# A change to a kernel

A Trainium2 kernel in Tile. Each change is traced through the code before it is run; then its result is given, and at the end why.

## The inputs

From the reference program:

~~~python
D_MODEL = 2048
BATCH = 1
SEQ = 256
DEPTH = 1
ATTN_HEADS = 8
HEAD_DIM = 128
ATTN_WIDTH = ATTN_HEADS * HEAD_DIM
CONV_WIDTH = D_MODEL // 2
CONV_K = 3
MOBA_BLOCK = 256
MOBA_TOP_K = 3
QUERY_CHUNK = 64
D_FF = 4 * D_MODEL
PLE_DIM = 256
RMS_EPS = 1e-6
IN_SIZES = (ATTN_WIDTH, ATTN_WIDTH, ATTN_WIDTH, CONV_WIDTH, CONV_WIDTH, CONV_WIDTH, D_MODEL, D_MODEL)
IN_COLS = sum(IN_SIZES)
kernel_name = 'hybrid_moba_shortconv_block'
_drawn_inputs = setup_inputs
def setup_inputs(seed: int = 0) -> dict:
    key = jax.random.key(seed)
    ks = jax.random.split(key, 16)
    f32 = jnp.float32
    def nrm(k, shape, scale):
        return jax.random.normal(k, shape, f32) * scale
    def gain(k, shape):
        return 1.0 + 0.05 * jax.random.normal(k, shape, f32)
    return {
        'x': nrm(ks[0], (BATCH, SEQ, D_MODEL), 1.0),
        'p': nrm(ks[1], (DEPTH, BATCH, SEQ, PLE_DIM), 1.0),
        'g_mix': gain(ks[2], (DEPTH, D_MODEL)),
        'w_in': nrm(ks[3], (DEPTH, D_MODEL, IN_COLS), D_MODEL ** -0.5),
        'g_q': gain(ks[4], (DEPTH, HEAD_DIM)),
        'g_k': gain(ks[5], (DEPTH, HEAD_DIM)),
        'w_conv': nrm(ks[6], (DEPTH, CONV_K, CONV_WIDTH), CONV_K ** -0.5),
        'w_attn_out': nrm(ks[7], (DEPTH, ATTN_WIDTH, D_MODEL), ATTN_WIDTH ** -0.5),
        'w_conv_out': nrm(ks[8], (DEPTH, CONV_WIDTH, D_MODEL), CONV_WIDTH ** -0.5),
        'w_o': nrm(ks[9], (DEPTH, D_MODEL, D_MODEL), D_MODEL ** -0.5),
        'g_mlp': gain(ks[10], (DEPTH, D_MODEL)),
        'w_up': nrm(ks[11], (DEPTH, D_MODEL, D_FF), D_MODEL ** -0.5),
        'w_down': nrm(ks[12], (DEPTH, D_FF, D_MODEL), D_FF ** -0.5),
        'g_ple': gain(ks[13], (DEPTH, D_MODEL)),
        'w_ple_gate': nrm(ks[14], (DEPTH, D_MODEL, D_MODEL), D_MODEL ** -0.5),
        'w_ple_proj': nrm(ks[15], (DEPTH, PLE_DIM, D_MODEL), PLE_DIM ** -0.5),
    }
def setup_inputs(seed=0):
    import zlib
    import numpy as np
    out = dict(_drawn_inputs(seed))
    spreads = {}
    factors = {'g_q': 8.0, 'g_k': 8.0, 'g_ple': 23.076}
    for name, (base, spread) in spreads.items():
        noise = np.random.default_rng([zlib.crc32(name.encode()), seed]).standard_normal(out[name].shape)
        drawn = base * np.exp(spread * noise) if base else spread * noise
        out[name] = __import__('jax').numpy.asarray(drawn.astype(out[name].dtype))
    for name, factor in factors.items():
        out[name] = (out[name] * factor).astype(out[name].dtype)
    return out
~~~

## The kernel

This version passes the check below.

~~~python
from contextlib import ExitStack
import concourse.bass as bass
import concourse.tile as tile
from concourse import mybir
from concourse.masks import make_causal_mask, make_identity
from concourse._compat import with_exitstack
F32 = mybir.dt.float32
F32R = mybir.dt.float32r
AF = mybir.ActivationFunctionType
ALU = mybir.AluOpType
AX = mybir.AxisListType
PSUM = bass.MemoryType.PSUM
N_SLOT = 41
N_PART = 8
P = 128
S = 256
D = 2048
NT = S // P
HEADS = 8
HD = 128
CW = 512
KU = 4
UNIT = 2048
HALF = UNIT // 2
EPS = 1e-6
SCALE = HD ** -0.5
MASKED = -3.0e38
G_MIX, G_MLP, G_PLE, G_Q, G_K, W_CONV = 0, 16, 32, 48, 49, 50
N_VEC = W_CONV + 24
@with_exitstack
def hybrid_block_kernel(ctx: ExitStack, tc: tile.TileContext, ins: dict, out: bass.AP):
    nc = tc.nc
    const = ctx.enter_context(tc.tile_pool(name="const", bufs=1))
    wp = ctx.enter_context(tc.tile_pool(name="wp", bufs=N_PART))
    bp = ctx.enter_context(tc.tile_pool(name="bp", bufs=N_SLOT))
    sm = ctx.enter_context(tc.tile_pool(name="sm", bufs=2))
    pp = ctx.enter_context(tc.tile_pool(name="pp", bufs=1, space=PSUM))
    dram = ctx.enter_context(tc.tile_pool(name="dram", bufs=1, space=bass.MemoryType.DRAM))
    def slot(shape, dtype, name):
        return bp.tile(shape, dtype, tag="slot", name=name)
    banks = {"acc": [0, 1, 2, 3, 4, 5], "tr": [6, 7]}
    def psum(kind, shape, name):
        i = banks[kind].pop(0)
        banks[kind].append(i)
        return pp.tile(shape, F32, tag=f"b{i}", name=name)
    def bank(name):
        return psum("acc", [P, CW], name)
    ordered = [False]
    def inorder(ins):
        return tc.keep_in_program_order(ins) if ordered[0] else ins
    def act(*args, **kw):
        return inorder(nc.scalar.activation(*args, **kw))
    def mm(*args, **kw):
        return inorder(nc.tensor.matmul(*args, **kw))
    def load(*args):
        return inorder(nc.sync.dma_start(*args))
    class vec_ops:
        def __getattr__(self, name):
            return lambda *args, **kw: inorder(getattr(nc.vector, name)(*args, **kw))
    dve = vec_ops()
    vec = const.tile([P, N_VEC], F32, name="vec")
    nc.scalar.dma_start(vec, ins["vec"])
    half = const.tile([P, 8], F32, name="half")
    dve.memset(half, -0.5)
    warm = const.tile([P, 8], F32, name="warm")
    act(warm, half, AF.Copy)
    ident = const.tile([P, P], F32, name="ident")
    make_identity(nc, ident)
    ones = const.tile([P, P], F32, name="ones")
    nc.gpsimd.memset(ones, 1.0)
    mask = const.tile([P, 3, P], F32, name="mask")
    make_causal_mask(nc, mask[:, 0, :], MASKED)
    nc.gpsimd.memset(mask[:, 1, :], 0.0)
    make_causal_mask(nc, mask[:, 2, :], MASKED)
    def col(i):
        return vec[:, i:i + 1]
    def rsqrt_mean(dst, sumsq, n, k):
        dve.tensor_scalar(dst, sumsq, 1.0 / n, EPS, op0=ALU.mult, op1=ALU.add)
        nc.gpsimd.tensor_tensor(dst, dst, half[:, :k], op=ALU.pow)
    def high(hi, src):
        act(hi, src, AF.Copy)
    def low(lo, src, hi):
        dve.tensor_sub(lo, src, hi.bitcast(F32))
    def split(hi, lo, src, gain=None):
        if gain is None:
            act(hi, src, AF.Copy)
            dve.tensor_sub(lo, src, hi.bitcast(F32))
        else:
            act(hi, src, AF.Copy, scale=gain)
            dve.scalar_tensor_tensor(lo, src, gain, hi.bitcast(F32), op0=ALU.mult, op1=ALU.subtract)
    def xsplit(xs, k, src, gain=None, room=None):
        x = slot([P, 2, S], F32R, "x") if room is None else room
        split(x[:, 0, :], x[:, 1, :], src, gain)
        xs[k] = x
    pending = []
    def run_pending(n):
        for _ in range(min(n, len(pending))):
            pending.pop(0)()
    def split_half(raw, step=HALF, between=None):
        hi = wp.tile([P, HALF], F32R, tag="hi", name="w_hi")
        lo = wp.tile([P, HALF], F32R, tag="lo", name="w_lo")
        for i in range(0, HALF, step):
            if between:
                between(i // step)
            split(hi[:, i:i + step], lo[:, i:i + step], raw[:, i:i + step])
        return hi, lo
    def load_unit(w):
        raw = wp.tile([P, UNIT], F32, tag="raw", name="raw", bufs=4)
        load(raw, w)
        return [split_half(raw[:, h * HALF:(h + 1) * HALF]) for h in range(2)]
    def load_half(w):
        raw = wp.tile([P, HALF], F32, tag="raw", name="raw", bufs=4)
        load(raw, w)
        return split_half(raw)
    def load_rows(w):
        raw = wp.tile([P, UNIT], F32, tag="raw", name="raw", bufs=4)
        load(raw.rearrange("p (n f) -> p n f", n=4), w.rearrange("n p f -> p n f"))
        src = raw.rearrange("p (n k m) -> p k n m", n=4, k=KU)
        halves = []
        for h in range(2):
            hi = wp.tile([P, HALF], F32R, tag="hi", name="w_hi")
            lo = wp.tile([P, HALF], F32R, tag="lo", name="w_lo")
            view = [t.rearrange("p (k n m) -> p k n m", n=4, k=2) for t in (hi, lo)]
            for j in range(2):
                split(view[0][:, j], view[1][:, j], src[:, 2 * h + j])
            halves.append((hi, lo))
        return halves
    def rows(units, xs, name, pops=1):
        nu = len(units)
        ps = [bank(f"ps_{name}_{t}") for t in range(NT)]
        for u, unit in enumerate(units):
            wt = unit()
            for j in range(KU):
                k = KU * u + j
                hi, lo = (p[:, (j % 2) * CW:(j % 2 + 1) * CW] for p in wt[j // 2])
                for t in range(NT):
                    xh, xl = (xs[k][:, i, t * P:(t + 1) * P] for i in range(2))
                    mm(ps[t], xh, hi, start=k == 0, stop=False)
                    mm(ps[t], xh, lo, start=False, stop=False)
                    mm(ps[t], xl, hi, start=False, stop=k == KU * nu - 1)
            run_pending(pops)
        return ps
    def qkv(c, loader=load_unit):
        return [lambda u=u: loader(ins["w_qkv"][c, u]) for u in range(4)]
    def tiles(wname, n, us=range(4)):
        w = ins[wname]
        return [lambda u=u: load_rows(w[n:n + 4, :, u * CW:(u + 1) * CW]) for u in us]
    def tile_of(wt, part, i):
        return wt[i // 8][part][:, (i % 8) * P:(i % 8 + 1) * P]
    def cols(wt, xs, name, at=0, nk=16, flush=None, ps=None):
        ps = bank(f"ps_{name}") if ps is None else ps
        def high(k):
            mm(ps, tile_of(wt, 0, at + k), xs[k].rearrange("p a s -> p (a s)"), start=k == 0, stop=k == nk - 1)
        for k in range(nk - 1):
            if k == flush:
                run_pending(len(pending))
            high(k)
        for k in range(nk):
            mm(ps[:, S:], tile_of(wt, 1, at + k), xs[k][:, 0, :], start=False, stop=False)
        high(nk - 1)
        return ps
    def summed(wt, xs, name, at=0, nk=16):
        ps = bank(f"ps_{name}")
        for k in range(nk):
            for part, i in ((0, 0), (0, 1), (1, 0)):
                mm(ps[:, :S], tile_of(wt, part, at + k), xs[k][:, i, :], start=(k, part, i) == (0, 0, 0), stop=k == nk - 1 and part == 1)
        return ps
    def total(dst, ps):
        act(dst, ps[:, S:], AF.Copy)
        dve.tensor_add(dst, ps[:, :S], dst)
    def temp(name):
        return sm.tile([P, S], F32, tag="temp", name=name, bufs=10)
    def square_sum(ss, i, src):
        if i == 0:
            act(ss, src, AF.Square)
        else:
            sq = sm.tile([P, 2, S], F32, tag="sq", name="sq", bufs=1)
            act(sq, src, AF.Square)
            dve.tensor_add(ss, ss, sq)
    def rstd_columns(ss, name):
        ps = psum("tr", [P, NT], f"ps_ss_{name}")
        for t in range(NT):
            for i in range(2):
                mm(ps[:, t:t + 1], ss[:, i, t * P:(t + 1) * P], ones[:, 0:1], start=i == 0, stop=i == 1)
        rstd = const.tile([P, NT], F32, name=f"rstd_{name}")
        rsqrt_mean(rstd, ps, D, NT)
        return rstd
    def rstd_rows(rstd, name):
        diag = slot([P, NT, P], F32, f"diag_{name}")
        for t in range(NT):
            dve.tensor_scalar_mul(diag[:, t, :], ident, rstd[:, t:t + 1])
        ps = psum("tr", [P, S], f"ps_rstd_{name}")
        mm(ps, ones, diag.rearrange("p t s -> p (t s)"), start=True, stop=True)
        row = const.tile([P, S], F32, name=f"rstd_row_{name}")
        act(row, ps, AF.Copy)
        return row
    xT, st0, xraw = {}, {}, {}
    ss0 = slot([P, 2, S], F32, "ss0")
    def load_first(w):
        raw = wp.tile([P, UNIT], F32, tag="raw", name="raw", bufs=4)
        at = len(xraw)
        for i in range(KU):
            load(raw[:, i * CW:(i + 1) * CW], w[:, i * CW:(i + 1) * CW])
            if i % 2 == 0:
                u = at + i // 2
                xraw[u] = slot([P, 2, S], F32, f"x_{u}")
                src = ins["xT"][u].rearrange("p (k s) -> p k s", s=S)
                if u == 0:
                    for k in range(2):
                        load(xraw[u][:, k, :], src[:, k, :])
                else:
                    load(xraw[u], src)
        def split_x(k):
            xsplit(xT, k, xraw[k // 2][:, k % 2, :], col(G_MIX + k))
        return [split_half(raw[:, h * HALF:(h + 1) * HALF], CW, lambda i: split_x(2 * (at + h) + i)) for h in range(2)]
    def x_stats():
        for u in range(8):
            pending.append(lambda u=u: square_sum(ss0, u, xraw[u]))
        pending.append(lambda: st0.update(col=rstd_columns(ss0, "mix")))
        pending.append(lambda: st0.update(row=rstd_rows(st0["col"], "mix")))
    qs, ks, vs = {}, {}, {}
    def tokens(ps, name):
        parts = []
        for t in range(NT):
            raw = slot([P, CW], F32, f"{name}_{t}")
            act(raw, ps[t], AF.Copy, scale=st0["col"][:, t:t + 1])
            parts.append(raw)
        return parts
    def qk_evac(ps, name):
        parts = tokens(ps, name)
        ssq = sm.tile([P, NT, 4], F32, tag="ssqh", name=f"ssq_{name}")
        for t in range(NT):
            junk = sm.tile([P, HD], F32, tag="junk", name="junk", bufs=1)
            for h in range(4):
                act(junk, parts[t][:, h * HD:(h + 1) * HD], AF.Square, accum_out=ssq[:, t, h:h + 1])
        rinv = sm.tile([P, NT, 4, 1], F32, tag="rinvh", name=f"rinv_{name}")
        rsqrt_mean(rinv.rearrange("p t h o -> p (t h o)"), ssq.rearrange("p t h -> p (t h)"), HD, NT * 4)
        for t in range(NT):
            heads = parts[t].rearrange("p (h d) -> p h d", d=HD)
            dve.tensor_mul(heads, heads, rinv[:, t].to_broadcast([P, 4, HD]))
        return parts
    attnT = {}
    def head(h):
        c, o = h // 4, (h % 4) * HD
        st = {}
        def qk_transpose():
            ps = psum("tr", [P, 2, S], f"tr_qk_{h}")
            for i, src in enumerate((qs[c], ks[c])):
                for t in range(NT):
                    nc.tensor.transpose(ps[:, i, t * P:(t + 1) * P], src[t][:, o:o + HD], ident)
            qk = slot([P, 2, S], F32, f"qkT_{h}")
            for i, g in enumerate((G_Q, G_K)):
                act(qk[:, i, :], ps[:, i, :], AF.Copy, scale=col(g))
            st["qk"] = qk
        def scores():
            qk = st["qk"]
            ps = psum("tr", [P, 3, P], f"ps_s_{h}")
            mm(ps[:, 0, :], qk[:, 0, :P], qk[:, 1, :P], start=True, stop=True)
            mm(ps[:, 1:3, :], qk[:, 0, P:], qk[:, 1, :], start=True, stop=True)
            s = slot([P, 3, P], F32, f"s_{h}")
            dve.scalar_tensor_tensor(s, ps, SCALE, mask, op0=ALU.mult, op1=ALU.add)
            nmax = sm.tile([P, NT], F32, tag="nmax", name=f"nmax_{h}")
            den = sm.tile([P, NT], F32, tag="den", name=f"den_{h}")
            for t, part in enumerate((s[:, 0, :], s[:, 1:3, :].rearrange("p a b -> p (a b)"))):
                dve.tensor_reduce(nmax[:, t:t + 1], part, axis=AX.X, op=ALU.max, negate=True)
                act(part, part, AF.Exp, bias=nmax[:, t:t + 1], accum_out=den[:, t:t + 1])
            dve.reciprocal(den, den)
            dve.tensor_scalar_mul(s[:, 0, :], s[:, 0, :], den[:, 0:1])
            dve.tensor_scalar_mul(s[:, 1:3, :], s[:, 1:3, :], den[:, 1:2])
            st["p"] = s
        def p_transpose():
            ps = psum("tr", [P, 3, P], f"tr_p_{h}")
            for i in range(3):
                nc.tensor.transpose(ps[:, i, :], st["p"][:, i, :], ident)
            pT = slot([P, 3, P], F32, f"pT_{h}")
            act(pT, ps, AF.Copy)
            st["pT"] = pT
        def values():
            pT = st["pT"]
            ps = psum("tr", [P, S], f"ps_o_{h}")
            mm(ps, vs[c][0][:, o:o + HD], pT[:, 0:2, :], start=True, stop=False)
            mm(ps[:, P:], vs[c][1][:, o:o + HD], pT[:, 2, :], start=False, stop=True)
            xsplit(attnT, h, ps)
        pending.extend((qk_transpose, scores, p_transpose, values))
    for c in range(2):
        if c == 0:
            ps_q = rows(qkv(0, load_first), xT, "q0")
            x_stats()
            ps_k = rows(qkv(2), xT, "k0", pops=3)
            qs[c], ks[c] = qk_evac(ps_q, "q0"), qk_evac(ps_k, "k0")
        else:
            qs[c] = qk_evac(rows(qkv(1), xT, "q1"), "q1")
            ks[c] = qk_evac(rows(qkv(3), xT, "k1"), "k1")
        vs[c] = tokens(rows(qkv(4 + c), xT, f"v{c}"), f"v{c}")
        for h in range(4 * c, 4 * c + 4):
            head(h)
    w_in = ins["w_in"]
    row0 = st0["row"]
    convT = {}
    for j in range(8):
        cc, cx, cb = temp("cc"), temp("cx"), temp("cb")
        for i, dst in ((1, cc), (2, cx), (0, cb)):
            total(dst, cols(load_unit(w_in[8 * i + j]), xT, f"conv{i}_{j}"))
            dve.tensor_mul(dst, dst, row0)
            run_pending(1)
        u = sm.tile([P, S + 2], F32, tag="u", name=f"u_{j}")
        nc.gpsimd.memset(u[:, 0:2], 0.0)
        dve.tensor_mul(u[:, 2:], cc, cx)
        y = temp("y")
        act(y, u[:, 2:], AF.Copy, scale=col(W_CONV + 16 + j))
        dve.scalar_tensor_tensor(y, u[:, 1:S + 1], col(W_CONV + 8 + j), y, op0=ALU.mult, op1=ALU.add)
        dve.scalar_tensor_tensor(y, u[:, 0:S], col(W_CONV + j), y, op0=ALU.mult, op1=ALU.add)
        dve.tensor_mul(y, y, cb)
        xsplit(convT, j, y)
    def transposed(n, src, done):
        ps = psum("tr", [P, 2, S], f"tr_{n}")
        for i in range(2):
            o = (n + i) % 4 * P
            for t in range(NT):
                nc.tensor.transpose(ps[:, i, t * P:(t + 1) * P], src[t][:, o:o + P], ident)
        done(n, ps)
    mT = {}
    def split_m(n, ps):
        room = wp.tile([P, 2, 2, S], F32R, tag="t", name="x_m", bufs=2) if n < 4 else None
        for i in range(2):
            xsplit(mT, n + i, ps[:, i, :], room=None if room is None else room[:, i])
    for c in range(4):
        gates = []
        for i in range(2):
            ps = rows(tiles("w_in", 24 + 16 * i + 4 * c), xT, f"g{i}_{c}", pops=2)
            g = [slot([P, CW], F32, f"g{i}_{c}_{t}") for t in range(NT)]
            for t in range(NT):
                act(g[t], ps[t], AF.Sigmoid, scale=st0["col"][:, t:t + 1])
            gates.append(g)
        run_pending(len(pending))
        for i, xs in enumerate((attnT, convT)):
            ps = rows(tiles("w_branch", 4 * c, range(2 * i, 2 * i + 2)), xs, f"y{i}_{c}")
            for t in range(NT):
                dve.tensor_mul(gates[i][t], ps[t], gates[i][t])
        for t in range(NT):
            dve.tensor_add(gates[0][t], gates[0][t], gates[1][t])
        for n in (4 * c, 4 * c + 2):
            pending.append(lambda n=n, m=gates[0]: transposed(n, m, split_m))
    r = {}
    def add_to_r(n, src):
        dst = r[n // 2][:, n % 2, :]
        for i in range(2):
            dve.tensor_add(dst, src[:, i * S:(i + 1) * S], dst)
    for u in range(8):
        r[u] = slot([P, 2, S], F32, f"r_{u}")
        load(r[u], ins["xT"][u].rearrange("p (k s) -> p k s", s=S))
    hT = {}
    ss1 = slot([P, 2, S], F32, "ss1")
    r_kept = [dram.tile([P, 2, S], F32, tag=f"r{u}", name=f"r_kept_{u}") for u in range(8)]
    for n in range(16):
        add_to_r(n, cols(load_unit(ins["w_o"][n]), mT, f"o_{n}", flush=12))
        xsplit(hT, n, r[n // 2][:, n % 2, :], col(G_MLP + n))
        if n % 2 == 1:
            square_sum(ss1, n // 2, r[n // 2])
            nc.gpsimd.dma_start(r_kept[n // 2], r[n // 2])
    LEAD = 6
    hP = {}
    row1 = None
    ss2 = slot([P, 2, S], F32, "ss2")
    uT, u_raw, wS, sums, wU, evac = {}, {}, {}, {}, {}, {}
    banks["acc"], banks["tr"] = [4, 5, 6], [2, 3]
    prod = {}
    units = []
    for q in range(4):
        units += [("up", i) for i in range(16 * q + (q > 0), 16 * q + 16 + (q < 3))]
        units += [("dn", (q, n)) for n in range(8, 16)]
    up_at = {i: g for g, (kind, i) in enumerate(units) if kind == "up"}
    NU = len(units)
    units += [("pg", (n, n + 1, h)) for h in (1, 0) for n in range(0, LEAD, 2)]
    gates = {}
    todo = [(j, x) for j in range(32) for x in range(4)]
    staged = []
    for g in range(NU + 1):
        kind = units[min(g, NU - 1)][0]
        quota = 2 if kind == "dn" or g >= 76 and g % 2 == 0 else 1
        some = []
        while todo and len(some) < quota and up_at[2 * todo[0][0] + 1] + 3 <= g:
            some.append(todo.pop(0))
        staged.append(some)
    assert not todo
    def stages(g):
        return staged[g] if 0 <= g < len(staged) else ()
    def gate_part(n, wt, ks, first):
        ps = gates[n]
        def high_part(k):
            mm(ps, wt[0][:, k % 8 * P:(k % 8 + 1) * P], hP[k].rearrange("p a s -> p (a s)"), start=first and k == ks[0], stop=not first and k == ks[-1])
        last = 2 if first else 1
        for k in ks[:-last]:
            high_part(k)
        for k in ks:
            mm(ps[:, S:], wt[1][:, k % 8 * P:(k % 8 + 1) * P], hP[k][:, 0, :], start=False, stop=False)
        for k in ks[-last:]:
            high_part(k)
    def load_raw(g):
        if g < len(units):
            kind, i = units[g]
            wU[g] = [wp.tile([P, UNIT], F32, tag="raw", name="raw", bufs=4)]
            if kind == "pg":
                for k, n in enumerate(i[:2]):
                    load(wU[g][0][:, k * HALF:(k + 1) * HALF], ins["w_ple_gate"][n][:, i[2] * HALF:(i[2] + 1) * HALF])
            else:
                load(wU[g][0], ins["w_up"][i] if kind == "up" else ins["w_down"][16 * i[0] + i[1]])
    def half_tiles(name):
        return tuple(wp.tile([P, HALF], F32R, tag=t, name=f"{name}_{t}") for t in ("hi", "lo"))
    def unit_half(g, h):
        if g >= len(units):
            return (lambda: None,) * 2
        raw = wU[g][0][:, h * HALF:(h + 1) * HALF]
        hi, lo = half_tiles("w")
        wU[g].append((hi, lo))
        return lambda: high(hi, raw), lambda: low(lo, raw, hi)
    def load_pair(j):
        q, k = j // 8, 2 * (j % 8)
        raw = wp.tile([P, 4, CW], F32, tag="raw", name="raw_s", bufs=4)
        for i, (n, d) in enumerate(((0, 0), (4, 1), (4, 0), (0, 1))):
            src = ins["w_down"][16 * q + n:16 * q + n + 4, :, (k + d) * P:(k + d + 1) * P]
            load(raw[:, i, :].rearrange("p (n m) -> p n m", n=4), src.rearrange("n p m -> p n m"))
        wS[j] = {"raw": raw}
    def sum_u(j):
        a11, a12, a21, a22 = (u_raw[2 * j + k][:, t * P:(t + 1) * P] for t in range(2) for k in range(2))
        s = slot([P, 4, P], F32, "s_raw")
        dve.tensor_add(s[:, 0, :], a21, a22)
        dve.tensor_sub(s[:, 1, :], s[:, 0, :], a11)
        dve.tensor_sub(s[:, 2, :], a11, a21)
        dve.tensor_sub(s[:, 3, :], a12, s[:, 1, :])
        sums[j] = s
    def keep(w, names, hi, lo):
        for i, name in enumerate(names):
            w[name] = hi[:, i * CW:(i + 1) * CW], lo[:, i * CW:(i + 1) * CW]
    def stage(j, x):
        w = wS[j]
        flat = "p a f -> p (a f)"
        if x == 0:
            if j not in sums:
                sum_u(j)
            hi, lo = half_tiles("b")
            keep(w, ("B11", "B22"), hi, lo)
            s = sums.pop(j)
            sh, sl = (slot([P, 4, P], F32R, f"s_{i}") for i in range(2))
            for i in range(4):
                w[f"S{i + 1}"] = sh[:, i, :], sl[:, i, :]
            return [], [(hi, lo, w["raw"][:, 0:2, :].rearrange(flat)), (sh, sl, s)]
        if x == 1:
            raw = w["raw"]
            t = w["t13"] = wp.tile([P, 2, CW], F32, tag="t", name="t13", bufs=2)
            hi, lo = half_tiles("t13")
            keep(w, ("T1", "T3"), hi, lo)
            return [lambda: dve.tensor_sub(t, raw[:, 0:2, :], raw[:, 2:3, :].to_broadcast([P, 2, CW]))], [(hi, lo, t.rearrange(flat))]
        if x == 2:
            raw, t13 = w["raw"], w["t13"]
            t = w["t24"] = wp.tile([P, 2, CW], F32, tag="t", name="t24", bufs=2)
            hi, lo = (slot([P, CW], F32R, f"b21_{n}") for n in range(2))
            w["B21"] = hi, lo
            return [
                lambda: dve.tensor_add(t[:, 0, :], raw[:, 1, :], t13[:, 0, :]),
                lambda: dve.tensor_sub(t[:, 1, :], t[:, 0, :], raw[:, 3, :]),
            ], [(hi, lo, raw[:, 3, :])]
        hi, lo = half_tiles("t24")
        keep(w, ("T2", "T4"), hi, lo)
        more = [lambda: sum_u(j + 1)] if j + 1 < 32 and 2 * j + 3 in u_raw else []
        return more, [(hi, lo, w["t24"].rearrange(flat))]
    def make_stages(some):
        made = [(x, *stage(j, x)) for j, x in some]
        for _, do, _ in made:
            for work in do:
                work()
        splits = [t for x in (0, 2, 3, 1) for y, _, ts in made if y == x for t in ts]
        for hi, _, src in splits:
            high(hi, src)
        for hi, lo, src in splits:
            low(lo, src, hi)
    PRODUCTS = ((("P1", "A11", "B11", 0, 3), ("P3", "S4", "B22", 0, 3)),
                (("P5", "S1", "T1", 0, 3), ("P7", "S3", "T3", 0, 2)),
                (("P7", "S3", "T3", 2, 3), ("P2", "A12", "B21", 0, 3)),
                (("P6", "S2", "T2", 0, 3), ("P4", "A22", "T4", 0, 3)))
    def products(j, x):
        for name, a, b, n0, n1 in PRODUCTS[x]:
            if j == 0 and n0 == 0:
                prod[name] = pp.tile([P, CW], F32, tag=f"b{int(name[1]) - 1}", name=name)
            if a[0] == "A":
                at = slice((int(a[1]) - 1) * P, int(a[1]) * P)
                xs = [uT[2 * j + int(a[2]) - 1][:, h, at] for h in range(2)]
            else:
                xs = wS[j][a]
            for n in range(n0, n1):
                mm(prod[name], xs[n == 2], wS[j][b][n == 1], start=(j, n) == (0, 0), stop=(j, n) == (31, 2))
    def evacuated(ps, name):
        st = slot([P, CW], F32, name)
        act(st, ps, AF.Copy)
        return st
    def up_sum(k, st):
        a = u_raw[k] = temp("a")
        dve.tensor_add(a, st[:, :S], st[:, S:])
        dve.scalar_tensor_tensor(a, a, 0.0, row1, op0=ALU.max, op1=ALU.mult)
    def up_high(k):
        act(u_raw[k], u_raw[k], AF.Square)
        uT[k] = slot([P, 2, S], F32R, "x")
        high(uT[k][:, 0, :], u_raw[k])
    def up_low(k):
        low(uT[k][:, 1, :], u_raw[k], uT[k][:, 0, :])
    def enter_high(n):
        hP[n] = slot([P, 2, S], F32R, "x")
        act(hP[n][:, 0, :], r[n // 2][:, n % 2, :], AF.Copy, scale=col(G_PLE + n))
    def enter_low(n):
        x = hP[n]
        dve.scalar_tensor_tensor(x[:, 1, :], r[n // 2][:, n % 2, :], col(G_PLE + n), x[:, 0, :].bitcast(F32), op0=ALU.mult, op1=ALU.subtract)
    squares = {}
    def square(u):
        squares[u] = sm.tile([P, 2, S], F32, tag="sq", name="sq", bufs=1) if len(squares) else ss2
        act(squares[u], r[u], AF.Square)
    def add_square(u):
        if squares[u] is not ss2:
            dve.tensor_add(ss2, ss2, squares[u])
    def dn_done(q, n, st):
        if q < 3 or n < 12:
            for i in range(2):
                nc.gpsimd.dma_start(r_kept[n // 2][:, n % 2, :], st[:, i * S:(i + 1) * S], accum_op=ALU.add)
        else:
            add_to_r(n, st)
    def load_r(u):
        r[u] = slot([P, 2, S], F32, f"r_{u}")
        nc.gpsimd.dma_start(r[u], r_kept[u])
    for g in range(2):
        load_raw(g)
        for h in range(2):
            for work in unit_half(g, h):
                work()
    load_raw(2)
    for g in range(NU):
        kind, i = units[g]
        ordered[0] = g > 1
        if g == 5:
            banks["acc"] = [7]
        load_raw(g + 3)
        for j, x in stages(g + 2):
            if x == 0:
                load_pair(j)
        if g == 85:
            for u in (0, 1, 2, 3, 6, 7):
                load_r(u)
        if g in (92, 94):
            load_r({92: 4, 94: 5}[g])
        if g == 94:
            praw = slot([P, 2, S], F32, "p")
            load(praw, ins["pT"].rearrange("p (k s) -> p k s", s=S))
        xs = hT if kind == "up" else {k: uT[16 * i[0] + k] for k in range(16)}
        ps = cols(wU[g][1:], xs, f"{kind}_{g}")
        if g == 0:
            rstd1 = rstd_columns(ss1, "mlp")
        if g == 1:
            row1 = rstd_rows(rstd1, "mlp")
        done = [n for n in range(g) if n in evac] if g > 1 else []
        ups = [units[n][1] for n in done if units[n][0] == "up"]
        on_act, on_dve = unit_half(g + 2, 0)
        on_act()
        for n in done:
            if units[n][0] == "up":
                up_sum(units[n][1], evac.pop(n))
        on_dve()
        for k in ups:
            up_high(k)
        for k in ups:
            up_low(k)
        for n in done:
            if units[n][0] == "dn":
                dn_done(*units[n][1], evac.pop(n))
        make_stages(stages(g))
        for work in unit_half(g + 2, 1):
            work()
        evac[g] = evacuated(ps, kind)
        if kind == "up" and i == 63:
            up_sum(i, evac.pop(g))
            up_high(i)
            up_low(i)
        for n in {94: (8, 9), 95: (10, 11, 12, 13, 14)}.get(g, ()):
            enter_high(n)
            enter_low(n)
            if n % 2 == 1:
                square(n // 2)
                add_square(n // 2)
        for j, x in stages(g - 1):
            products(j, x)
    half_of = {(n, h): (NU + n // 2 + (1 - h) * LEAD // 2, n % 2) for n in range(LEAD) for h in range(2)}
    def half_gate(n, h):
        g, i = half_of[n, h]
        if h == 1:
            gates[n] = bank(f"ps_pg_{n}")
        gate_part(n, wU[g][1 + i], range(8 * h, 8 * h + 8), h == 1)
    def prepare(n, h):
        g, i = half_of[n, h]
        if i == 0 and g not in wU:
            load_raw(g)
        return unit_half(g, i)
    def split_gate(n, h):
        for work in prepare(n, h):
            work()
    turned = {}
    def turn(n, m):
        transposed(n, m, lambda n, ps: turned.update({n // 2: ps}))
    def end_r(u):
        dve.tensor_add(r[u], turned[u], r[u])
        for n in (2 * u, 2 * u + 1):
            enter_high(n)
        square(u)
    def enter(u):
        for n in (2 * u, 2 * u + 1):
            enter_low(n)
    load_raw(NU + 3)
    banks["acc"], banks["tr"] = [7, 5, 1, 3, 4, 2], [0, 6]
    p1 = evacuated(prod["P1"], "p1")
    dn_done(3, 15, evac.pop(NU - 1))
    enter_high(15)
    u2, c11, u3, c12, c21, c22 = (slot([P, CW], F32, n) for n in ("u2", "c11", "u3", "c12", "c21", "c22"))
    dve.tensor_add(u2, prod["P6"], p1)
    enter_low(15)
    square(7)
    dve.tensor_add(c11, prod["P2"], p1)
    dve.tensor_add(u3, prod["P7"], u2)
    dve.tensor_sub(c21, u3, prod["P4"])
    half_gate(0, 1)
    turn(0, (c11, c21))
    high_4, low_4 = prepare(4, 1)
    high_4()
    dve.tensor_sub(c12, u2, prod["P5"])
    dve.tensor_sub(c22, u3, prod["P5"])
    dve.tensor_add(c12, c12, prod["P3"])
    half_gate(1, 1)
    turn(2, (c11, c21))
    end_r(0)
    add_square(7)
    low_4()
    enter(0)
    half_gate(2, 1)
    turn(4, (c12, c22))
    high_5, low_5 = prepare(5, 1)
    end_r(1)
    high_5()
    add_square(0)
    low_5()
    enter(1)
    half_gate(3, 1)
    turn(6, (c12, c22))
    end_r(2)
    add_square(1)
    split_gate(0, 0)
    enter(2)
    half_gate(4, 1)
    end_r(3)
    add_square(2)
    split_gate(1, 0)
    enter(3)
    add_square(3)
    half_gate(5, 1)
    pT = {}
    for k in range(2):
        xsplit(pT, k, praw[:, k, :])
    split_gate(2, 0)
    for n in range(2):
        half_gate(n, 0)
        if n == 0:
            rstd2 = rstd_columns(ss2, "ple")
            split_gate(3, 0)
    ordered[0] = False
    def finish(n, gate, proj):
        y = temp(f"o_{n}")
        if n < 15:
            total(y, gate)
            dve.tensor_mul(y, y, row2)
        else:
            dve.tensor_mul(y, gate[:, :S], row2)
        act(y, y, AF.Sigmoid)
        if n < 15:
            z = temp(f"proj_{n}")
            if n < 4:
                dve.tensor_add(z, proj[:, :S], proj[:, S:])
            else:
                total(z, proj)
        else:
            z = proj[:, :S]
        dve.tensor_mul(y, z, y)
        dve.tensor_add(y, y, r[n // 2][:, n % 2, :])
        load(out[n * P:(n + 1) * P, :], y)
    ready, projs = [], {}
    for n in range(16):
        if n == 0:
            wproj = load_half(ins["w_ple_proj"][0])
            for m in range(4):
                projs[m] = evacuated(cols([wproj], pT, f"proj_{m}", at=2 * m, nk=2, ps=psum("tr", [P, CW], f"ps_proj_{m}")), "proj")
        elif n % 4 == 0:
            wproj = load_half(ins["w_ple_proj"][n // 4])
        if n < LEAD:
            if n >= 2:
                if n >= 4:
                    split_gate(n, 0)
                half_gate(n, 0)
            gate = gates[n]
        else:
            gate = (cols if n < 15 else summed)(load_unit(ins["w_ple_gate"][n]), hP, f"pg_{n}")
        if n < 4:
            proj = projs[n]
        else:
            proj = (cols if n < 15 else summed)([wproj], pT, f"proj_{n}", at=2 * (n % 4), nk=2)
        ready.append((n, gate, proj))
        if n == 0:
            continue
        if n == 1:
            row2 = rstd_rows(rstd2, "ple")
        for args in ready:
            finish(*args)
        ready = []
def _chunks(w):
    import numpy as _np
    k, n = w.shape
    w = w.reshape(k // (KU * P), KU, P, n // CW, CW).transpose(3, 0, 2, 1, 4)
    return _np.ascontiguousarray(w).reshape(n // CW, k // (KU * P), P, UNIT)
def _tiles(w):
    import numpy as _np
    k, n = w.shape
    w = w.reshape(k // D, 16, P, n // P, P).transpose(0, 3, 2, 1, 4)
    return _np.ascontiguousarray(w).reshape(-1, P, UNIT)
def kernel(**inputs):
    import numpy as _np
    import concourse.bacc as _bacc
    from concourse.bass_utils import run_bass_kernel_spmd as _run
    a = {k: _np.asarray(v) for k, v in inputs.items()}
    def pairs(v):
        t = v.T.reshape(-1, 2, P, S).transpose(0, 2, 1, 3)
        return _np.ascontiguousarray(t).reshape(-1, P, 2 * S)
    lay = {"xT": pairs(a["x"][0]), "pT": pairs(a["p"][0, 0])[0]}
    rows = [a[k][0].reshape(-1, P) for k in ("g_mix", "g_mlp", "g_ple", "g_q", "g_k", "w_conv")]
    lay["vec"] = _np.ascontiguousarray(_np.concatenate(rows, axis=0).T)
    w_in = a["w_in"][0]
    lay["w_qkv"] = _chunks(w_in[:, :3 * HEADS * HD])
    lay["w_in"] = _tiles(w_in[:, 3 * HEADS * HD:])
    lay["w_branch"] = _tiles(_np.concatenate([a["w_attn_out"][0], a["w_conv_out"][0]], axis=0))
    for k in ("w_o", "w_up", "w_down", "w_ple_gate"):
        lay[k] = _tiles(a[k][0])
    w = a["w_ple_proj"][0].reshape(2, P, 4, 4, P).transpose(2, 1, 3, 0, 4)
    lay["w_ple_proj"] = _np.ascontiguousarray(w).reshape(4, P, HALF)
    nc = _bacc.Bacc("TRN2", target_bir_lowering=False, num_devices=1)
    ins = {
        k: nc.dram_tensor(f"in_{k}_dram", v.shape, mybir.dt.from_np(v.dtype), kind="ExternalInput").ap()
        for k, v in lay.items()
    }
    out = nc.dram_tensor("out_dram", (D, S), F32, kind="ExternalOutput").ap()
    with tile.TileContext(nc) as tc:
        hybrid_block_kernel(tc, ins, out)
    r = _run(nc, [{f"in_{k}_dram": v for k, v in lay.items()}], core_ids=[0])
    return _np.ascontiguousarray(r.results[0]["out_dram"].T).reshape(1, S, D)
~~~

## The check

Each version is built for the chip and then run in the instruction-level simulator with its race detector on. The run must end, and the outputs must be finite and agree with the reference within bounds. A version can fail by a data race, a semaphore race, a deadlock, NaN or inf, wrong values, a read of memory that it has not written, or a refusal by the build. The simulator fills memory that was never written with NaN and refuses most reads of bytes that still belong to an earlier tile. Tile gives a tile its slot at its first write; tiles of one tag take their slots in the order in which the code first writes them, while other ready work may be reordered; a deadlock over slots is found when the kernel is built.

## Change 1, to the kernel above

~~~diff
--- before.py
+++ after.py
@@ -6,6 +6,7 @@
 from concourse._compat import with_exitstack
 F32 = mybir.dt.float32
 F32R = mybir.dt.float32r
+BF16 = mybir.dt.bfloat16
 AF = mybir.ActivationFunctionType
 ALU = mybir.AluOpType
 AX = mybir.AxisListType
@@ -60,6 +61,11 @@
     dve = vec_ops()
     vec = const.tile([P, N_VEC], F32, name="vec")
     nc.scalar.dma_start(vec, ins["vec"])
+    zero = const.tile([P, CW], BF16, name="zero")
+    dve.memset(zero, 0.0)
+    idle = psum("tr", [P, CW], "idle")
+    for _ in range(9):
+        mm(idle, zero[:, :P], zero, start=True, stop=True)
     half = const.tile([P, 8], F32, name="half")
     dve.memset(half, -0.5)
     warm = const.tile([P, 8], F32, name="warm")
@@ -196,28 +202,68 @@
         return row
     xT, st0, xraw = {}, {}, {}
     ss0 = slot([P, 2, S], F32, "ss0")
-    def load_first(w):
-        raw = wp.tile([P, UNIT], F32, tag="raw", name="raw", bufs=4)
-        at = len(xraw)
-        for i in range(KU):
-            load(raw[:, i * CW:(i + 1) * CW], w[:, i * CW:(i + 1) * CW])
-            if i % 2 == 0:
-                u = at + i // 2
-                xraw[u] = slot([P, 2, S], F32, f"x_{u}")
-                src = ins["xT"][u].rearrange("p (k s) -> p k s", s=S)
-                if u == 0:
-                    for k in range(2):
-                        load(xraw[u][:, k, :], src[:, k, :])
-                else:
-                    load(xraw[u], src)
-        def split_x(k):
-            xsplit(xT, k, xraw[k // 2][:, k % 2, :], col(G_MIX + k))
-        return [split_half(raw[:, h * HALF:(h + 1) * HALF], CW, lambda i: split_x(2 * (at + h) + i)) for h in range(2)]
-    def x_stats():
-        for u in range(8):
-            pending.append(lambda u=u: square_sum(ss0, u, xraw[u]))
-        pending.append(lambda: st0.update(col=rstd_columns(ss0, "mix")))
+    def load_x(u, k=None):
+        if u not in xraw:
+            xraw[u] = slot([P, 2, S], F32, f"x_{u}")
+        src = ins["xT"][u].rearrange("p (k s) -> p k s", s=S)
+        if k is None:
+            load(xraw[u], src)
+        else:
+            load(xraw[u][:, k, :], src[:, k, :])
+    def first_chunks(chunks, names):
+        ps = [[bank(f"ps_{name}_{t}") for t in range(NT)] for name in names]
+        wt, raw = {}, {}
+        ordered[0] = True
+        def load_w(k, c):
+            raw[k, c] = slot([P, CW], F32, "raw_first")
+            load(raw[k, c], ins["w_qkv"][chunks[c], k // KU][:, k % KU * CW:(k % KU + 1) * CW])
+        def product(c, k):
+            hi, lo = (p[:, k % 2 * CW:(k % 2 + 1) * CW] for p in wt[c, k // 2])
+            for i, w in ((0, hi), (0, lo), (1, hi)):
+                for t in range(NT):
+                    mm(ps[c][t], xT[k][:, i, t * P:(t + 1) * P], w, start=k == 0 and (i, w) == (0, hi), stop=k == 15 and i == 1)
+        def parts(c, k):
+            if k % 2 == 0:
+                wt[c, k // 2] = tuple(wp.tile([P, HALF], F32R, tag=n, name=f"w_{n}") for n in ("hi", "lo"))
+            return [p[:, k % 2 * CW:(k % 2 + 1) * CW] for p in wt[c, k // 2]]
+        for k in range(16):
+            if k == 0:
+                load_w(0, 0)
+                load_x(0, 0)
+                load_w(0, 1)
+                load_w(0, 2)
+                load_x(0, 1)
+            else:
+                for c in range(3):
+                    load_w(k, c)
+                if k % 2 == 1 and k < 15:
+                    load_x(k // 2 + 1)
+        for k in range(16):
+            src, gain = xraw[k // 2][:, k % 2, :], col(G_MIX + k)
+            x = xT[k] = slot([P, 2, S], F32R, "x")
+            w = [parts(c, k) for c in range(3)]
+            if k < 4:
+                high(w[0][0], raw[k, 0])
+                dve.tensor_scalar(x[:, 0, :], src, gain, None, op0=ALU.mult)
+                low(w[0][1], raw[k, 0], w[0][0])
+                dve.scalar_tensor_tensor(x[:, 1, :], src, gain, x[:, 0, :].bitcast(F32), op0=ALU.mult, op1=ALU.subtract)
+            else:
+                split(x[:, 0, :], x[:, 1, :], src, gain)
+            for c in range(k < 4, 3):
+                split(w[c][0], w[c][1], raw[k, c])
+            if k % 2 == 1:
+                square_sum(ss0, k // 2, xraw[k // 2])
+            if k < 12:
+                for c in range(3):
+                    product(c, k)
+        for c in range(3):
+            for k in range(12, 16):
+                product(c, k)
+            if c == 0:
+                st0["col"] = rstd_columns(ss0, "mix")
+        ordered[0] = False
         pending.append(lambda: st0.update(row=rstd_rows(st0["col"], "mix")))
+        return ps
     qs, ks, vs = {}, {}, {}
     def tokens(ps, name):
         parts = []
@@ -284,14 +330,13 @@
         pending.extend((qk_transpose, scores, p_transpose, values))
     for c in range(2):
         if c == 0:
-            ps_q = rows(qkv(0, load_first), xT, "q0")
-            x_stats()
-            ps_k = rows(qkv(2), xT, "k0", pops=3)
+            ps_q, ps_k, ps_v = first_chunks((0, 2, 4), ("q0", "k0", "v0"))
             qs[c], ks[c] = qk_evac(ps_q, "q0"), qk_evac(ps_k, "k0")
+            vs[c] = tokens(ps_v, "v0")
         else:
             qs[c] = qk_evac(rows(qkv(1), xT, "q1"), "q1")
             ks[c] = qk_evac(rows(qkv(3), xT, "k1"), "k1")
-        vs[c] = tokens(rows(qkv(4 + c), xT, f"v{c}"), f"v{c}")
+            vs[c] = tokens(rows(qkv(5), xT, "v1"), "v1")
         for h in range(4 * c, 4 * c + 4):
             head(h)
     w_in = ins["w_in"]
~~~

### Trace

1. Hunks in order.
 - A `BF16` name is added.
 - `zero` [P, 512] bf16 joins the `const` pool. `idle` takes a "tr" PSUM bank and nine matmuls write it.
 - `load_first` and `x_stats` go. `load_x` and `first_chunks` come: 48 `raw_first` tiles of tag "slot", 8 `xraw`, 16 `xT`, `wp` tags hi/lo, six "acc" banks, `ss0`, and `ordered[0] = True` over the whole function.
 - The q0, k0 and v0 projections come from one call. v1 keeps `rows(qkv(5), ...)`.

2. The warm-up. `dve.memset(zero, 0.0)` writes all of `zero` before `mm(idle, zero[:, :P], zero, ...)` reads it. The stationary operand is [128, 128], the moving one [128, 512], and the fp32 output is 2048 bytes, one bank. `banks["tr"]` gives 6 and becomes [7, 6]. Each matmul has `start=True, stop=True`, and nothing reads `idle`. The next use of bank 6 is another tile of tag b6, which Tile orders after these writes. This is legal.

3. Space, in bytes per partition, since 1024 are added.
 - `bp`: 41 × 2048 = 83968.
 - `wp`: hi and lo 2 × 8 × 4096 = 65536; raw 4 × 8192 = 32768; t 2 × 4096 = 8192.
 - `sm`: temp 10240, sq 2048, junk 512, u 2 × 1056 = 2112, small tiles 256.
 - `const`: vec 320, half and warm 64, ident 512, ones 512, mask 1536, rstd 96, rows 3072, zero 1024.
 - The sum is 212768. The Trainium skill (SBUF page) gives about 208 KiB usable, or 212992. It fits, with very little left, if padding is 32 bytes.

4. PSUM flags. `ps` holds two banks for each of three names, so banks 0 to 5, each its own accumulation group. `start=k == 0 and (i, w) == (0, hi)` is true for the first product of each `t`. For `lo` the comparison is with a different access pattern, and for i = 1 the first members differ. So each bank should be started once. `stop` comes at k = 15, i = 1. The order c, then k from 12 to 15, continues the same groups. No bank is shared.

5. The hi/lo tiles: do 8 slots hold? Each pair of k takes three of each tag. For k = 14 the tiles are numbers 22 to 24 and need numbers 14 to 16, which belong to k = 8 and 9 (the second of them) and to k = 10. Number 16 is the first of the pair k = 10 (pairs 0 to 5 take 1 to 18, so pair 5 is 16 to 18). Its last readers are products at k = 11, written before the deferred ones on PE. They are free in time. That closes, provided the loop itself runs.

6. `raw_first` uses which tag? `raw[k, c] = slot([P, CW], F32, "raw_first")` calls `bp.tile(shape, dtype, tag="slot", name=name)`; only the name differs. So these tiles share the `N_SLOT = 41` slots with `xraw`, `xT` and `ss0`.

7. Does the load loop fit those slots? The first `for k in range(16)` writes every raw and `xraw` before the second loop begins.
 - k = 0: raw 3, `xraw[0]` 1, total 4.
 - k = 1: 3 raws and `xraw[1]`, total 8. k = 2: 11. k = 3: 15.
 - k = 5: 22. k = 7: 29. k = 9: 36. k = 10: 39.
 - k = 11: `raw[11, 0]` is 40, `raw[11, 1]` is 41, `raw[11, 2]` is 42.
 - End: 48 + 8 = 56 tiles.
 `ss0` was created earlier but is first written by `square_sum` at k = 1 of the second loop, so it takes no slot yet. Tile 42 needs a release, which by itself is only a wait.

8. Who can release one of the first 41? `raw[0, 0]` is read by `high(w[0][0], raw[0, 0])` on ScalarE and by `low(w[0][1], raw[0, 0], w[0][0])` on VectorE. It is free only after the `low`. `xraw[0]` is read by the x split at k = 0 and 1 and by `square_sum(ss0, 0, xraw[0])`, later still. All other raws are released by later `split` calls, each of which ends in a `dve.tensor_sub`.

9. What stands before that `low` on VectorE? With k = 0 the branch `if k < 4` writes
 `dve.tensor_scalar(x[:, 0, :], src, gain, None, op0=ALU.mult)`
 and then `low(w[0][1], ...)`. Both go through `inorder`, and `ordered[0] = True` was set at the top of `first_chunks`, so `keep_in_program_order` holds the `low` behind the `tensor_scalar`. Every later subtraction that would release a raw is behind it too.

10. Can that `tensor_scalar` run? Its destination `x = xT[0] = slot([P, 2, S], F32R, "x")` is first written by it, and needs a "slot" slot. In code order it is tile 57 of the tag, after all 56 load tiles. Tiles of one tag are first written in code order, so `xT[0]` waits for tiles 42 to 56, which wait for releases.

11. Might another order save it? Were `xT[0]` allowed ahead of the loads still waiting, the 41 slots would already be held by 33 + 2 = 35 raws (k = 0 to 10, then `raw[11, 0]` and `raw[11, 1]`) and 6 `xraw` tiles (u = 0 to 5). None can be released without VectorE passing the `tensor_scalar`. ScalarE can run `high` for c = 0, 1 and 2 into `wp` tiles, but that releases nothing. Tiles written before this function in tag "slot": none, since `ss0` is unwritten. The cycle is closed: load of `raw[11, 2]` → release of a raw → `low` on VectorE → `tensor_scalar` into `xT[0]` → a slot after `raw[11, 2]`.

12. Remaining places. `st0["col"]` is set by `rstd_columns` at c = 0, after `square_sum` for u = 7, and before `tokens` reads it. `st0["row"]` is still pending and is run within the q1 `rows`, well before `row0 = st0["row"]`. `vs[0]` is set before `head(0..3)` work is popped. No further fault is seen.

13. Weighing. The flags, space, warm-up and name order close. The 56 load tiles against 41 slots, with the first releasing instruction ordered behind a write that itself needs a slot, is a cycle on every schedule that keeps the stated order. It is met while the kernel is built. The forecast is a deadlock over slots at `raw[11, 2]`.

Verdict before the run: it deadlocks (chance of passing: 5 in 100).

### Result

The version deadlocked.

~~~text
DeadlockException: Deadlock detected!
Tile u_2_1861 (needed by I-1862, InstMemset from kernel.py::352) is waiting for a slot of tag 'u' of pool 'sm' (bufs=2); all of that tag's slots are held by u_0_1511, u_1_1683.
Tile raw_first_197 (needed by I-198, InstDMACopy from kernel.py::57) is waiting for a slot of tag 'slot' of pool 'bp' (bufs=41); all of that tag's slots are held by raw_first_114, raw_first_118, raw_first_120, raw_first_123, raw_first_125, raw_first_127, raw_first_131, raw_first_133, raw_first_135, raw_first_137, raw_first_139, raw_first_141, raw_first_145, raw_first_147, raw_first_149, raw_first_151, raw_first_153, raw_first_155, raw_first_159, raw_first_161, raw_first_163, raw_first_165, raw_first_167, raw_first_169, raw_first_173, raw_first_175, raw_first_177, raw_first_179, raw_first_181,  [cut]
Tile raw_976 (needed by I-977, InstDMACopy from kernel.py::57) is waiting for a slot of tag 'raw' (without tag= or offset=, a tile's tag is its name) of pool 'wp' (bufs=4); all of that tag's slots are held by raw_783, raw_824, raw_866, raw_914.
If the tiles on a line above must be live at the same time, raise bufs= for their tag or give some of them another tag.
  line 796, in kernel: with tile.TileContext(nc) as tc:
~~~

## Trying a fix

Steps 7 to 11 found this fault: raw_first_197, waiting for one of the 41 slots of tag 'slot', is likely raw[11, 2]; the holder list is cut. The u and raw lines look consequential. A repair must place each step's xT write ahead of distant loads.

~~~diff
--- before.py
+++ after.py
@@ -227,5 +227,5 @@
                 wt[c, k // 2] = tuple(wp.tile([P, HALF], F32R, tag=n, name=f"w_{n}") for n in ("hi", "lo"))
             return [p[:, k % 2 * CW:(k % 2 + 1) * CW] for p in wt[c, k // 2]]
-        for k in range(16):
+        def load_step(k):
             if k == 0:
                 load_w(0, 0)
@@ -239,5 +239,9 @@
                 if k % 2 == 1 and k < 15:
                     load_x(k // 2 + 1)
+        for k in range(6):
+            load_step(k)
         for k in range(16):
+            if k + 6 < 16:
+                load_step(k + 6)
             src, gain = xraw[k // 2][:, k % 2, :], col(G_MIX + k)
             x = xT[k] = slot([P, 2, S], F32R, "x")
~~~

Loads now lead the splits by six steps. The tag's peak comes at k = 9: 21 raws, 4 xraw, 10 xT and ss0, so 36 of 41 slots, and each later load waits only for earlier splits. SBUF is unchanged, by the trace just under the limit. The remaining risks are that margin and a fault in the new projections that the deadlock hid; both look small. Chance of passing: 87 in 100.

The patched version passed the check.

It was not run on a chip. The patch cures the fault and gives up issuing every load ahead of the splits. "The tag's peak" holds only within `first_chunks`: at `g0_3`, 16 `xT` and eight each of `attnT`, `convT` and `mT` already hold 40. "only for earlier splits" is too narrow, since `square_sum` also releases `xraw` slots. "must place" is too strict: a tag of their own, with slots enough, for the `xT` tiles and `ss0` would break the cycle too. That was not run.

## Why change 1 failed

The rule is the one stated with the check: Tile gives a tile its slot at its first write, and tiles of one tag are first written in code order. A release that is held, here by `keep_in_program_order`, behind the first write of a tile later in that order than a waiting tile can therefore never free a slot for the waiting tile. Before the change, `load_first` took its raws from the `raw` tag of `wp` and traced each unit's splits before the next unit's loads.

On a chip. The build stops while the instructions are being ordered, so no program exists and nothing reaches a chip.

The trace in hindsight. Steps 7 to 11 decided it, and the result confirms the tag and the pool. The numbering of the printed holders, carried on past the cut, makes `raw_first_197` the tile `raw[11, 2]`.

Step 8 is false where it says "All other raws are released by later `split` calls": `raw[1, 0]`, `raw[2, 0]` and `raw[3, 0]` go through `high` and `low`, since `range(k < 4, 3)` skips c = 0. Their release is still a VectorE subtraction behind the same write, so the cycle stands.

Step 4 assumed how `==` compares two access patterns; the patched version keeps that line and passed, which settles the doubt in the simulator. In step 5, "(the second of them)" is unclear: numbers 14 and 15 are the second and third tiles of the pair k = 8 and 9, both last read at k = 9, so its answer stands. The byte total in step 3, 212768, recounts correctly. No second fault showed.

To carry over. When a change writes many tiles of one tag ahead of their use, count the first writes per tag in code order against `bufs`, and check whether every release of a tile that already holds a slot is held behind the first write of a later tile of the same tag.
